# A change to a kernel

A Trainium2 kernel in raw Bass. Each change is traced through the code before it is run; then its result is given, and at the end why.

## The inputs

From the reference program:

~~~python
D_MODEL = 1024
BATCH = 1
SEQ = 256
DEPTH = 2
GRID_W = 64
CTX_LEN = 256
NA_HEAD_DIM = 64
NA_HEADS = (D_MODEL // 2) // NA_HEAD_DIM
NA_WIDTH = NA_HEADS * NA_HEAD_DIM
NA_KH = 8
NA_KW = 16
ML_HEAD_DIM = 128
ML_HEADS = (D_MODEL // 2) // ML_HEAD_DIM
ML_WIDTH = ML_HEADS * ML_HEAD_DIM
ML_CHUNK = 128
ML_GATE_CAP = 15.0
AB_IN_WIDTH = 3 * NA_WIDTH + 4 * ML_WIDTH + 4 * ML_HEADS
RW_HEAD_DIM = 64
RW_HEADS = D_MODEL // RW_HEAD_DIM
RW_DECAY_LORA = 64
RW_AAA_LORA = 64
RW_GATE_LORA = 160
RW_GN_EPS = 64e-5
D_FF = 4 * D_MODEL
ROPE_BASE = 10000.0
NORM_EPS = 1e-6
N_EVEN = (DEPTH + 1) // 2
N_ODD = DEPTH // 2
BLOCK = 128
D_FF_2 = 2816
EPS = 1e-6
SB_HEADS = 8
SB_HEAD_DIM = 64
SB_WIDTH = SB_HEADS * SB_HEAD_DIM
SG_GROUPS = 8
SG_GROUP_DIM = 64
SG_WIDTH = SG_GROUPS * SG_GROUP_DIM
SG_CHUNK = 128
EVEN_IN = 3 * SB_WIDTH + 2 * SG_WIDTH
EVEN_MIX = SB_WIDTH + SG_WIDTH
MLA_HEADS = 16
MLA_NOPE = 64
MLA_ROPE = 32
MLA_QK = MLA_NOPE + MLA_ROPE
MLA_V = 64
MLA_Q_LORA = 512
def setup_inputs(seed=0):
    out = dict(first_inputs(seed))
    for name, value in second_inputs(seed + 1).items():
        if name != "x":
            out[name + "_2"] = value
    return out
def setup_inputs(seed=0):
    import zlib
    import numpy as np
    out = dict(_drawn_inputs(seed))
    spreads = {}
    factors = {'na_q_norm': 8.0,
     'na_k_norm': 8.0,
     'na_rpb': 8.0,
     'ml_head_norm': 8.0,
     'rw_w1': 8.0,
     'rw_w2': 8.0,
     'rw_a0': 7.715,
     'rw_lnx_w': 6.427,
     'rw_lnx_b': 8.0,
     'ffn_pre_norm_2': 5.851,
     'mix_norm_2': 4.069,
     'sgu_ln_gain_2': 8.0,
     'sgu_ln_bias_2': 8.0,
     'mla_q_lora_gain_2': 8.0,
     'mla_kv_lora_gain_2': 8.0,
     'mla_q_gain_2': 8.0,
     'mla_k_gain_2': 8.0,
     'xmem_norm_2': 8.0,
     'xmem_mem_norm_2': 8.0,
     'xmem_q_gain_2': 8.0,
     'xmem_k_gain_2': 8.0,
     'ffn_post_norm_2': 7.003}
    for name, (base, spread) in spreads.items():
        noise = np.random.default_rng([zlib.crc32(name.encode()), seed]).standard_normal(out[name].shape)
        drawn = base * np.exp(spread * noise) if base else spread * noise
        out[name] = jnp.asarray(drawn.astype(out[name].dtype))
    for name, factor in factors.items():
        out[name] = (out[name] * factor).astype(out[name].dtype)
    return out
~~~

## The kernel

This version passes the check below. Parts that the changes do not touch are left out, as marked.

~~~python
from contextlib import ExitStack
from itertools import chain
import numpy as np
import concourse.bass as bass
from concourse import mybir
ALU = mybir.AluOpType
ACT = mybir.ActivationFunctionType
F32 = mybir.dt.float32
F32R = mybir.dt.float32r
I32 = mybir.dt.int32
AX = mybir.AxisListType
P = 128
# ... lines 13 to 83 left out
    def wait_ge(self, sem, value):
        if self.passed.get(sem.name, 0) < value:
            self.eng.wait_ge(sem, value)
            self.passed[sem.name] = value
def bidir_dual_stack(nc, a, out, scratch_mod, scratch_rpb, noted):
    const_at, n_const = constant_columns()
    with ExitStack() as ctx:
        def sb(name, shape, dt=F32):
            return ctx.enter_context(nc.sbuf_tensor(name, shape, dt))
        sems, count, now, stages, own, tiles = {}, {}, {}, {}, {}, {}
        def sem(name):
            if name not in sems:
                sems[name] = ctx.enter_context(nc.semaphore(name))
            return sems[name]
        def stage(side, name):
            stages[side.name] = name
# ... lines 100 to 104 left out
        def up(side, event=None):
            name = f"{stages[side.name]}_by_{side.name}"
            own[side.name] = (add(name, 1, event), count[name])
            return own[side.name][0], 1
# ... lines 109 to 112 left out
        def when(event):
            if noted is None:
                return sem("uncounted"), 1
            name, value = noted[event]
            return sem(name), value
# ... lines 118 to 183 left out
        def plan_ada(layer, n0, ns):
            for n in range(n0, n0 + ns):
                plan((f"ada{layer}", n, 0), a["ada_w"][layer], KT, 512 * n, 512)
# ... lines 187 to 250 left out
        def raw_view(name):
            return ring[:, slab_at[name] % RING, :].rearrange("p (k n) -> p k n", k=8)
        def low_view(name):
# ... lines 254 to 256 left out
        def high_act(act, name, halves=(0, 1)):
# ... lines 258 to 262 left out
            for h in halves:
                k = slice(4 * h, min(4 * h + 4, rows))
                nc.scalar.copy(high_view(name)[:, k, :], raw_view(name)[:, k, :]).then_inc(*up(act, ("high", name, h)))
        def low_dve(dve, name, h):
            stage(dve, "split")
            k = slice(4 * h, min(4 * h + 4, slab_rows(name)))
            dve.wait_ge(*when(("high", name, h)))
            nc.vector.tensor_tensor(low_view(name)[:, k, :], raw_view(name)[:, k, :],
                                    high_view(name).bitcast(F32)[:, k, :], ALU.subtract)\
                .then_inc(*up(dve, ("low", name, h)))
# ... lines 273 to 279 left out
        def parts(name):
            high, low = high_view(name), low_view(name)
            return ((high, 0), (high, 1), (low, 0))
        def rows3_pe(pe, name, lhs, kt, n_total, banks, tiles=(0, 1), first=0, key=None, hidden=None):
            stage(pe, "rows")
            for n in range(first, n_total // 512):
                for k0 in range(0, kt, 8):
                    w = (name, n, k0 // 8)
                    nk = min(8, kt - k0)
                    for t in range(2):
# ... lines 290 to 292 left out
                        for k in range(nk):
# ... lines 294 to 297 left out
                            if k % 4 == 0:
                                pe.wait_ge(*when(("low", w, k // 4)))
# ... lines 300 to 424 left out
        def norm_out_act(act, key):
# ... lines 426 to 430 left out
            for k in range(KT):
# ... lines 432 to 441 left out
                if dest is not None:
                    ins.then_inc(*up(act, (key, "high", k)))
# ... lines 444 to 447 left out
        def norm_out_dve(dve, key):
# ... lines 449 to 451 left out
            for k in range(KT):
# ... lines 453 to 463 left out
                elif shift is None:
                    dve.wait_ge(*when((key, "high", 2 * b + 1)))
                    ins = nc.vector.scalar_tensor_tensor(dest[1][:, k, :], src_, scale[:, k:k + 1],
                                                         dest[0].bitcast(F32)[:, k, :], ALU.mult, ALU.subtract)
                else:
                    dve.wait_ge(*when((key, "high", 2 * b + 1)))
# ... lines 470 to 473 left out
                    ins = nc.vector.tensor_tensor(dest[1][:, k, :], full, dest[0].bitcast(F32)[:, k, :], ALU.subtract)
# ... lines 475 to 515 left out
        def first_mod_dve(dve):
# ... lines 517 to 529 left out
            def low_x(k):
                dve.wait_ge(*when(("first high", k)))
                nc.vector.tensor_tensor(hT_parts[:, k, :], hT[:, k, :], ab_high_x.bitcast(F32)[:, k, :], ALU.subtract)\
                    .then_inc(*up(dve, ("first", "low", k)))
# ... lines 534 to 538 left out
        def first_high_act(act):
            stage(act, "norm")
            for k in range(KT):
                act.wait_ge(*when(("first", k)))
                nc.scalar.copy(ab_high_x[:, k, :], hT[:, k, :]).then_inc(*up(act, ("first high", k)))
# ... lines 544 to 620 left out
        def bias_pool(pool):
            stage(pool, "bias")
            pool.wait_ge(*when(("dma", "rpb")))
            pool.wait_ge(*when(("ada", "full", 0)))
            nc.gpsimd.dma_start(scratch_rpb, pad.unsqueeze(1).to_broadcast([56, 64, 127]))\
                .then_inc(landing("rpb rows"), 16)
            pool.wait_ge(*when(("dma", "rpb rows")))
            for r in range(4):
                qt, r2 = divmod(r, 2)
                nc.gpsimd.dma_start(nab[64 * r2:64 * r2 + 64, qt, :, :, :].rearrange("p a b c -> p (a b) c"), bass.AP(tensor=scratch_rpb.tensor, offset=(3 - r) * 8 * 64 * 127 + 63,
                                  ap=[[126, 64], [64 * 127, 32], [1, 64]]))\
                    .then_inc(landing("bias"), 16)
            pool.wait_ge(*when(("dma", "bias")))
            pool.wait_ge(*when(("dma", "const rest")))
            nc.gpsimd.tensor_tensor(
                nab.rearrange("p a b c d -> p (a b c) d"),
                nab.rearrange("p a b c d -> p (a b c) d"),
                cst("window_add").unsqueeze(1).to_broadcast([P, 64, 64]), ALU.add).then_inc(*up(pool, "bias ready"))
            pool.wait_ge(*latest(pool))
        def ada_bias_pool(pool, part):
            layer, n0, ns, base = ADA_PARTS[part]
            for v in range(2):
                nc.gpsimd.dma_start(adab[base + v:base + 4 * ns:4, :],
                                    a["ada_b"][layer, 512 * n0:512 * (n0 + ns)].rearrange("(i f) -> i f", f=512))\
                    .then_inc(landing(f"ada_b {part}"), 16)
        def late_bias_pool(pool):
            stage(pool, "bias")
            layer, n0, ns, base = ADA_PARTS[2]
            pool.wait_ge(*when(("mod", "turned", 0)))
            nc.gpsimd.memset(adab[base:base + 4 * ns, :], 0.0).then_inc(*up(pool))
            pool.wait_ge(*latest(pool))
            ada_bias_pool(pool, 2)
        def setup_pe(pe):
            pe.wait_ge(*when(("dma", "const")))
            for i, (rows, ev) in enumerate(((ROWS_A, "vec_a"), (ROWS_B, "vec_b"))):
                pe.wait_ge(*when(("dma", ev)))
                pe.wait_ge(*bank(i, ("vec", i)))
                n = rows["rows"]
                nc.tensor.transpose(psum[:, i, 0:n], sc[0:n, i, 0:P], ident[0:n, 0:n]).then_inc(*up(pe, ("vec", "turned", i)))
        def setup_dve(dve):
            for i, (col, rows) in enumerate(((colA, ROWS_A), (colB, ROWS_B))):
                dve.wait_ge(*when(("vec", "turned", i)))
                n = rows["rows"]
                nc.vector.tensor_copy(col[:, 0:n], psum[:, i, 0:n]).then_inc(*up(dve, ("read", ("vec", i))))
                dve.wait_ge(*latest(dve))
        def setup_act(act):
            act.wait_ge(*when(("read", ("vec", 1))))
            act.wait_ge(*when("csil zero"))
            for i, name in enumerate(("c", "c_ctx")):
                nc.scalar.activation(silu[:, :, i], colB[:, ROWS_B[name]:ROWS_B[name] + 8], ACT.Silu).then_inc(*up(act))
                act.wait_ge(*latest(act))
            nc.scalar.copy(csil_parts[:, :, 28:30], silu).then_inc(*up(act, "silu high"))
        def silu_low_dve(dve):
            stage(dve, "setup")
            dve.wait_ge(*when("silu high"))
            nc.vector.tensor_tensor(csil_parts[:, :, 30:32], silu, csil[:, :, 28:30], ALU.subtract)\
                .then_inc(*up(dve, "silu c"))
        ADA_PARTS = ((0, 0, 4, 0), (0, 4, 8, 32), (1, 0, 4, 0), (1, 4, 8, 64))
        ADA_BANK = (2, 6, 7, 0)
        ADA_FIRST = (None, 0, 32, 48)
        def ada_slab(g):
            return ("ada0", 4 + g // 4, 0) if g < 32 else ("ada1", g // 4 - 8, 0)
        def ada_quarter(view, g):
            return view(ada_slab(g))[:, 2 * (g % 4):2 * (g % 4) + 2, :]
        def ada_high_at(g):
            return area(1024 * (g % 4) if g < 48 else (16400, 20496)[g % 2], 2, 512, rounded=True)
        def ada_high_act(act, g):
            held = stages[act.name]
            stage(act, "ada_split")
            act.wait_ge(*when(("slab", slab_at[ada_slab(g)])))
            if g < 4:
                act.wait_ge(*when(("qk", "turned", 7)))
            elif g < 48:
                act.wait_ge(*when(("ada quarter", g - 4)))
            elif g < 50:
                act.wait_ge(*when("gate columns full"))
            else:
                act.wait_ge(*when(("ada quarter", g - 2)))
            nc.scalar.copy(ada_high_at(g), ada_quarter(raw_view, g)).then_inc(*up(act, ("ada high", g)))
            stage(act, held)
        def ada_low_dve(dve, g):
            held = stages[dve.name]
            stage(dve, "ada_split")
            dve.wait_ge(*when(("ada high", g)))
# ... lines 705 to 717 stand in the diff
            return 3 * (u + 1) // 2 - 3 * u // 2
        def ada_matmuls(pe, part):
            layer, n0, ns, base = ADA_PARTS[part]
            rows = psum[0:4 * ns, ADA_BANK[part], :]
            stage(pe, "ada")
            pe.wait_ge(*bank(ADA_BANK[part], ("ada", part)))
            pe.wait_ge(*when("silu c"))
            pe.wait_ge(*when(("dma", f"ada_b {part}")))
            pe.wait_ge(*when(("dma", "const")))
            at = slice(base, base + 4 * ns)
            nc.tensor.matmul(rows, ident[at, at], adab[at, :], start=True, stop=False)
            for i in range(ns):
                name = (f"ada{layer}", n0 + i, 0)
                live = slice(28 - 4 * i, 28 - 4 * i + 4 * ns)
                for q in range(4):
                    stage(pe, "ada")
                    last = i == ns - 1 and q == 3
                    if part == 0:
                        s = slab(pe, name)
                        for k in (2 * q, 2 * q + 1):
                            ins = nc.tensor.matmul(rows, csil[:, k, live], s[:, k, :], start=False, stop=last and k == 7)
                    else:
                        g = ADA_FIRST[part] + 4 * i + q
                        pe.wait_ge(*when(("ada low", g)))
                        high, low = ada_high_at(g), ada_quarter(low_view, g)
                        for j in range(2):
                            for w in (high, low):
                                ins = nc.tensor.matmul(rows, csil_parts[:, 2 * q + j, live], w[:, j, :], start=False,
                                                       stop=last and j == 1 and w is low)
                    if part or q == 3:
                        ins.then_inc(*up(pe, ("ada", "full", part) if last else None))
                        here = (f"ada_by_{pe.name}", count[f"ada_by_{pe.name}"])
                        if part:
                            now[("ada quarter", g)] = here
                        if q == 3:
                            now[("used", slab_at[name])] = here
                    yield
        def fill(pe, queue, n):
            held = stages[pe.name]
            for _ in range(n):
                next(queue, None)
            stage(pe, held)
        def ada_rows_act(act, part):
            stage(act, "ada")
            layer, n0, ns, base = ADA_PARTS[part]
            act.wait_ge(*when(("ada", "full", part)))
            nc.scalar.copy(adab[base:base + 4 * ns, :], psum[0:4 * ns, ADA_BANK[part], :])\
                .then_inc(*up(act, ("read", ("ada", part))))
            also(("ada", "rows", part), ("read", ("ada", part)))
        def ada_turn_pe(pe, part, b):
            stage(pe, "ada")
            layer, n0, ns, base = ADA_PARTS[part]
            at = slice(base, base + 4 * ns)
            pe.wait_ge(*when(("ada", "rows", part)))
            pe.wait_ge(*bank(b, ("mod", part)))
            for j in range(4):
                ins = nc.tensor.matmul(psum[:, b, 2 * ns * j:2 * ns * j + 2 * ns], adab[at, P * j:P * j + P],
                                       cst("pairsum")[at, 0:2 * ns], start=True, stop=True)
            ins.then_inc(*up(pe, ("mod", "turned", part)))
        def ada_sum_pe(pe, part, b):
            stage(pe, "ada")
            layer, n0, ns, base = ADA_PARTS[part]
            at = slice(base, base + 4 * ns)
            pe.wait_ge(*bank(b, ("sum", part)))
            nc.tensor.matmul(psum[0:2 * ns, b, :], cst("pairsum")[at, 0:2 * ns], adab[at, :], start=True, stop=True)\
                .then_inc(*up(pe, ("sum", "full", part)))
        def ada_sum_act(act, part, b):
            stage(act, "ada")
            layer, n0, ns, base = ADA_PARTS[part]
            act.wait_ge(*when(("sum", "full", part)))
            nc.scalar.copy(adab[base:base + 2 * ns, :], psum[0:2 * ns, b, :]).then_inc(*up(act, ("read", ("sum", part))))
            also(("ada", "sums", part), ("read", ("sum", part)))
        def ada_turn_dve(dve, part, b):
            stage(dve, "ada")
            layer, n0, ns, base = ADA_PARTS[part]
            dve.wait_ge(*when(("mod", "turned", part)))
            src = psum[:, b, 0:8 * ns].rearrange("p (j i v) -> p v i j", j=4, v=2)
            for v in range(2):
                at = 48 * v + 4 * n0
                ins = nc.vector.tensor_copy(modcol[:, layer, at:at + 4 * ns].rearrange("p (i j) -> p i j", j=4), src[:, v])
                ins.then_inc(*up(dve, ("read", ("mod", part)) if v else None))
            dve.wait_ge(*latest(dve))
        def ada_store_pool(pool, part):
            stage(pool, "ada")
            layer, n0, ns, base = ADA_PARTS[part]
            pool.wait_ge(*when(("ada", "sums", part)))
# ... lines 804 to 827 left out
        def ab_raw(n, h):
            v = raw_view(("ab_in", n, 0))
            return v[:, :, P:2 * P] if n == 7 else v[:, 4 * h:4 * h + 4, :]
        def ab_low(n, h):
            v = low_view(("ab_in", n, 0))
            return v[:, :, P:2 * P] if n == 7 else v[:, 4 * h:4 * h + 4, :]
        def ab_high_at(n, h):
            if n == 7:
                return low_view(("ab_in", 7, 0))[:, :, 2 * P:3 * P]
            return ab_high[h]
        def ab_high_act(act, n, h):
# ... lines 839 to 844 left out
            nc.scalar.copy(ab_high_at(n, h), ab_raw(n, h)).then_inc(*up(act, ("ab high", n, h)))
        def ab_low_dve(dve, n, h):
            stage(dve, "ab_split")
            dve.wait_ge(*when(("ab high", n, h)))
            nc.vector.tensor_tensor(ab_low(n, h), ab_raw(n, h), ab_high_at(n, h).bitcast(F32), ALU.subtract)\
                .then_inc(*up(dve, ("ab low", n, h)))
        def ab_pad_dve(dve):
            stage(dve, "ab_split")
            dve.wait_ge(*when(("slab", slab_at[("ab_in", 7, 0)])))
            v = raw_view(("ab_in", 7, 0))
# ... lines 855 to 859 left out
        def ab_in_pe(pe):
            stage(pe, "ab")
            for i, n in enumerate(AB_ORDER):
                for h in range(1 if n == 7 else 2):
                    pe.wait_ge(*when(("ab low", n, h)))
                    high, low = ab_high_at(n, h), ab_low(n, h)
                    if n == 7:
                        pe.wait_ge(*bank(4, "gates"))
                        for k in range(KT):
                            for j, (w, y) in enumerate(((high, ab_high_x), (high, hT_parts), (low, ab_high_x))):
# ... lines 870 to 875 left out
                    for k in range(4 * h, 4 * h + 4):
                        if i == 0:
                            pe.wait_ge(*when(("first", "low", k)))
                        for t in range(4):
# ... lines 880 to 883 left out
                            for j, (w, y) in enumerate(((high, ab_high_x), (high, hT_parts), (low, ab_high_x))):
# ... lines 885 to 1026 left out
        def att_dve(dve, key, units, scale, probs=True, after_first=(), mem_after={}, rows=None, split=None):
# ... lines 1028 to 1070 left out
            for step, i in unit_tick(len(units), maximum, normalise):
# ... lines 1072 to 1075 left out
                if step is normalise and split is not None:
                    for g in split(i):
                        ada_low_dve(dve, g)
# ... lines 1079 to 1120 left out
        def out_high_act(act, name, k, n):
            held = stages[act.name]
            act.wait_ge(*latest(act))
            stage(act, "out")
            nc.scalar.copy(out_high[:, k:k + n, :], hT[:, k:k + n, 0:256]).then_inc(*up(act, (name, "high", k + n - 1)))
            for j in range(n - 1):
                also((name, "high", k + j), (name, "high", k + n - 1))
            stage(act, held)
        def out_low_dve(dve, name, k, n=1):
            held = stages[dve.name]
            stage(dve, "out")
            dve.wait_ge(*when((name, "high", k + n - 1)))
            nc.vector.tensor_tensor(hT_parts[:, k:k + n, 0:256], hT[:, k:k + n, 0:256],
                                    out_high.bitcast(F32)[:, k:k + n, :], ALU.subtract)\
# ... lines 1135 to 1137 left out
            stage(dve, held)
# ... lines 1139 to 1218 left out
        def decay_dve(dve):
# ... lines 1220 to 1225 left out
            for z in range(2):
                for t in range(4):
                    s = slice(P * t, P * t + P)
                    nc.vector.tensor_tensor_scan(scan_view(gb[0:4, z, s], z), mlD[0:4, 0, 0:128],
                                                        scan_view(gl[0:4, z, s], z), 0.0, ALU.add, ALU.subtract).then_inc(*up(dve))
                    dve.wait_ge(*latest(dve))
            for z in range(2):
                nc.vector.scalar_tensor_tensor(gi[0:4, z, :], capped[2 * z], 15.0, gb[0:4, z, :],
                                                      ALU.mult, ALU.subtract).then_inc(*up(dve))
                dve.wait_ge(*latest(dve))
            for j in range(4):
                for z in range(2):
# ... lines 1238 to 1247 left out
                    nc.vector.tensor_scalar(gw[0:4, z, s], gi[0:4, z, s], gm[0:4, z, last:last + 1], None,
                                                   ALU.subtract).then_inc(*up(dve))
                    dve.wait_ge(*latest(dve))
                    nc.vector.tensor_scalar(gv[0:4, z, s], gm[0:4, z, s], m0, None, ALU.subtract).then_inc(*up(dve))
# ... lines 1252 to 1282 left out
            dve.wait_ge(*latest(dve))
        def rope_pool(pool):
            stage(pool, "rope")
            for event in [("read", ("ab_in", n, t)) for n in (3, 4) for t in range(2)]:
                pool.wait_ge(*when(event))
            for t in range(4):
                pool.wait_ge(*when(("ab_in", "full", 6, t)))
            for y in (qb, kb):
                for t in range(2):
                    v = y[:, t, :].rearrange("p (h c u f) -> p h c u f", h=4, c=2, u=2)
                    c = cst("cos2d")[:, 64 * t:64 * t + 64].rearrange("p (c f) -> p c f", c=2)
                    s = cst("sin2d")[:, 64 * t:64 * t + 64].rearrange("p (c f) -> p c f", c=2)
                    tmp = [hT[:, 4 + j, 0:256].rearrange("p (h c f) -> p h c f", h=4, c=2) for j in range(4)]
                    for c_ in range(2):
                        for j, (half_, w) in enumerate(((0, c), (1, s), (0, s), (1, c))):
                            nc.gpsimd.tensor_tensor(tmp[j][:, :, c_, :], v[:, :, c_, half_, :],
                                                           w[:, c_, :].unsqueeze(1).to_broadcast([P, 4, 32]), ALU.mult).then_inc(*up(pool))
                            pool.wait_ge(*latest(pool))
                        nc.gpsimd.tensor_tensor(v[:, :, c_, 0, :], tmp[0][:, :, c_, :], tmp[1][:, :, c_, :],
                                                       ALU.subtract).then_inc(*up(pool))
                        pool.wait_ge(*latest(pool))
                        nc.gpsimd.tensor_tensor(v[:, :, c_, 1, :], tmp[2][:, :, c_, :], tmp[3][:, :, c_, :],
                                                       ALU.add).then_inc(*up(pool, ("roped", t)))
                        pool.wait_ge(*latest(pool))
            nc.gpsimd.memset(vb[:, :, :, 128:129], 1.0).then_inc(*up(pool, "v ones"))
            pool.wait_ge(*latest(pool))
        def mlT_pe(pe):
            stage(pe, "mlT")
            pe.wait_ge(*when(("roped", 1)))
            for event in [("read", ("ab_in", n, t)) for n in (3, 4) for t in range(4)]:
                pe.wait_ge(*when(event))
            for i in range(8):
                pe.wait_ge(*bank(4 + i % 4, ("mlT", i)))
                for h in range(4):
                    ins = nc.tensor.transpose(psum[:, 4 + i % 4, P * h:P * h + P],
                                              (qb, kb)[i % 2][:, i // 2, P * h:P * h + P], ident)
                ins.then_inc(*up(pe, ("mlT", "full", i)))
        def mlT_act(act):
            stage(act, "mlT")
            act.wait_ge(*when(("qk", "turned", 7)))
            act.wait_ge(*when(("ada", "full", 2)))
            for i in range(8):
                act.wait_ge(*when(("mlT", "full", i)))
                nc.scalar.copy((qbT, kbT)[i % 2][:, :, P * (i // 2):P * (i // 2) + P],
                                      psum[:, 4 + i % 4, :].rearrange("p (f t) -> p f t", f=4)).then_inc(*up(act, ("read", ("mlT", i))))
        def ml_pe(pe, queue):
            stage(pe, "ml")
            pe.wait_ge(*when(("read", ("mlT", 7))))
            pe.wait_ge(*when("v ones"))
            sel = cst("select4").rearrange("p (h m) -> p h m", h=4)
            for h in range(4):
                pe.wait_ge(*bank(1, ("ml", "S", h)))
                for t in range(4):
                    ins = nc.tensor.matmul(psum[:, 1, P * t:P * t + P], kbT[:, h, P * t:P * t + P],
                                           qbT[:, h, P * t:P * t + P], start=True, stop=True)
                ins.then_inc(*up(pe, ("ml", "S full", h)))
                for z in range(2):
                    pe.wait_ge(*bank(2 + z, ("ml", "M", h, z)))
                    nc.tensor.matmul(psum[:, 2 + z, :], sel[0:4, h, :], gm[0:4, z, :], start=True, stop=True).then_inc(*up(pe, ("ml", "M full", h, z)))
                for j in range(4):
                    for z in range(2):
                        t = ORDER[z][j]
                        i = 4 * h + j
                        b = 4 + z + 2 * (j % 2)
                        s = slice(P * t, P * t + P)
                        pe.wait_ge(*bank(b, ("ml", "P", i, z)))
                        if j == 0:
                            pe.wait_ge(*when(("ml", "W", h, z)))
                            pe.wait_ge(*when(("ml", "K", h, z)))
                        nc.tensor.matmul(psum[:, b, 0:129], mlW[:, z, s], vb[:, t, h, :], start=True, stop=True)
                        nc.tensor.matmul(psum[:, b, 258:387], mlK[:, z, s], vb[:, t, h, :], start=True, stop=True)
                        pe.wait_ge(*when(("ml", "state", i, z)))
                        nc.tensor.matmul(psum[:, b, 129:258], qbT[:, h, s], mlC[:, z, :], start=True, stop=True).then_inc(*up(pe, ("ml", "P full", i, z)))
                        fill(pe, queue, 1)
        def ml_act(act):
            stage(act, "ml")
            for h in range(4):
                for z in range(2):
                    act.wait_ge(*when(("ml", "D", h, z)))
                    nc.scalar.activation(mlD[:, z, :], mlD[:, z, :], ACT.Exp, scale=-1.0).then_inc(*up(act, ("ml", "E", h, z)))
                    act.wait_ge(*latest(act))
                for g in range(48 + 8 * h, 56 + 8 * h):
                    ada_high_act(act, g)
                if h == 0:
                    cat_high_act(act)
                    stage(act, "ml")
            for half_ in range(2):
                ab_out_high_act(act, 0, half_)
        def ml_pool(pool):
            stage(pool, "ml")
            pool.wait_ge(*when("v ones"))
            pool.wait_ge(*when(("read", "gate columns")))
            pool.wait_ge(*when(("roped", 1)))
            for h in range(4):
                for z in range(2):
                    if h:
                        pool.wait_ge(*when(("ml", "P full", 4 * h - 1, z)))
                    for t in range(4):
# ... lines 1381 to 1388 stand in the diff
            for h in range(4):
                for z in range(2):
                    dve.wait_ge(*when(("ml", "M full", h, z)))
                    for t in range(4):
                        nc.vector.tensor_scalar(mlD[:, z, P * t:P * t + P], psum[:, 2 + z, P * t:P * t + P],
                                                       mlc[:, 0, z, t, h:h + 1], 0.0, ALU.subtract, ALU.max).then_inc(*up(dve, ("ml", "D", h, z)))
                    also(("read", ("ml", "M", h, z)), ("ml", "D", h, z))
                for z in range(2):
                    dve.wait_ge(*when(("ml", "E", h, z)))
                    dve.wait_ge(*when(("ml", "S full", h)))
                    if h:
                        dve.wait_ge(*when(("ml", "P full", 4 * h - 1, z)))
                    nc.vector.tensor_tensor(mlD[:, z, :].rearrange("p (t s) -> p t s", t=4),
                                                   mlD[:, z, :].rearrange("p (t s) -> p t s", t=4),
                                                   mask[z].unsqueeze(1).to_broadcast([P, 4, P]), ALU.mult).then_inc(*up(dve))
                    dve.wait_ge(*latest(dve))
                    nc.vector.tensor_tensor(mlW[:, z, :], psum[:, 1, :], mlD[:, z, :], ALU.mult).then_inc(*up(dve, ("ml", "W", h, z)))
                    dve.wait_ge(*latest(dve))
                    nc.vector.memset(mlC[:, z, :], 0.0).then_inc(*up(dve, ("ml", "state", 4 * h, z)))
                    dve.wait_ge(*latest(dve))
                also(("read", ("ml", "S", h)), ("ml", "W", h, 1))
                for j in range(4):
                    for z in range(2):
# ... lines 1412 to 1417 stand in the diff
                        y, den = mlY[:, z, :], stat[:, 128 + z:129 + z]
                        dve.wait_ge(*when(("ml", "P full", i, z)))
                        if j < 3:
                            nc.vector.scalar_tensor_tensor(mlC[:, z, :], mlC[:, z, :], dec[:, h, z, t:t + 1],
                                                                  psum[:, b, 258:387], ALU.mult, ALU.add).then_inc(*up(dve, ("ml", "state", i + 1, z)))
                            dve.wait_ge(*latest(dve))
                        nc.vector.tensor_scalar(y, psum[:, b, 129:258], mlc[:, 2, z, t, h:h + 1], None, ALU.mult).then_inc(*up(dve))
                        dve.wait_ge(*latest(dve))
                        nc.vector.tensor_tensor(y, psum[:, b, 0:129], y, ALU.add).then_inc(*up(dve, ("read", ("ml", "P", i, z))))
                        dve.wait_ge(*latest(dve))
                        nc.vector.tensor_scalar(den, y[:, 128:129], -1.0, mlc[:, 3, z, t, h:h + 1],
                                                       ALU.mult, ALU.max).then_inc(*up(dve))
                        dve.wait_ge(*latest(dve))
                        nc.vector.tensor_tensor(den, den, y[:, 128:129], ALU.max).then_inc(*up(dve))
                        dve.wait_ge(*latest(dve))
                        nc.vector.reciprocal(den, den).then_inc(*up(dve))
                        dve.wait_ge(*latest(dve))
                        seen_first = ORDER[0].index(t) < ORDER[1].index(t) or (ORDER[0].index(t) == ORDER[1].index(t))
                        first = (z == 0) if seen_first else (z == 1)
                        if first:
                            nc.vector.tensor_scalar(hs[:, t, h, :], y[:, 0:128], den, None, ALU.mult).then_inc(*up(dve))
                            dve.wait_ge(*latest(dve))
                        else:
                            nc.vector.scalar_tensor_tensor(hs[:, t, h, :], y[:, 0:128], den, hs[:, t, h, :],
                                                                  ALU.mult, ALU.add).then_inc(*up(dve, ("ml", "h", i, z)))
                            dve.wait_ge(*latest(dve))
                for k in ((0,), (1, 2), (3,), ())[h]:
                    cat_low_dve(dve, k)
                stage(dve, "ml")
        def merge_dve(dve):
            stage(dve, "merge")
            for t in range(4):
                nc.vector.tensor_tensor(sc[:, t % 2, :].rearrange("p (h d) -> p h d", h=4), hs[:, t], hs[:, t],
                                               ALU.mult).then_inc(*up(dve))
                dve.wait_ge(*latest(dve))
                nc.vector.tensor_reduce(stat[:, 16 + 4 * t:20 + 4 * t],
                                               sc[:, t % 2, :].rearrange("p (h d) -> p h d", h=4), AX.X, ALU.add).then_inc(*up(dve, ("merge", "squares")))
                dve.wait_ge(*latest(dve))
            dve.wait_ge(*when(("merge", "rstd")))
            for t in range(4):
                nc.vector.tensor_tensor(hs[:, t], hs[:, t],
                                               stat[:, 16 + 4 * t:20 + 4 * t].unsqueeze(2).to_broadcast([P, 4, P]), ALU.mult).then_inc(*up(dve))
                dve.wait_ge(*latest(dve))
                nc.vector.tensor_tensor(hs[:, t], hs[:, t], so[:, t, :].rearrange("p (h d) -> p h d", h=4),
                                               ALU.mult).then_inc(*up(dve, ("merge", "gated", t)))
                dve.wait_ge(*latest(dve))
            for t in range(4):
                dve.wait_ge(*when(("merge high", t)))
                for h in range(4):
                    at = ROWS_A["head_norm"] + h
                    nc.vector.scalar_tensor_tensor(hT_parts[:, 4 + h, P * t:P * t + P], psum[:, t, P * h:P * h + P],
                                                   colA[:, at:at + 1], cat_high[1].bitcast(F32)[:, h, P * t:P * t + P],
                                                   ALU.mult, ALU.subtract).then_inc(*up(dve, ("merge low", t)))
                also(("read", ("merge", t)), ("merge low", t))
        def merge_act(act):
            stage(act, "merge")
            for t in range(4):
                act.wait_ge(*when(("merge", "turned", t)))
                for h in range(4):
                    at = ROWS_A["head_norm"] + h
                    nc.scalar.activation(cat_high[1][:, h, P * t:P * t + P], psum[:, t, P * h:P * h + P], ACT.Copy,
                                         scale=colA[:, at:at + 1]).then_inc(*up(act, ("merge high", t)))
        def merge_pool(pool):
            stage(pool, "merge")
            pool.wait_ge(*when(("merge", "squares")))
            nc.gpsimd.tensor_scalar(stat[:, 16:32], stat[:, 16:32], 1.0 / 128, EPS, ALU.mult, ALU.add).then_inc(*up(pool))
            pool.wait_ge(*latest(pool))
            nc.gpsimd.tensor_tensor(stat[:, 16:32], stat[:, 16:32], half[:, 0:16], ALU.pow).then_inc(*up(pool, ("merge", "rstd")))
            pool.wait_ge(*latest(pool))
        def merge_pe(pe):
            stage(pe, "merge")
            for t in range(4):
                pe.wait_ge(*when(("merge", "gated", t)))
                pe.wait_ge(*bank(t, ("merge", t)))
                for h in range(4):
                    ins = nc.tensor.transpose(psum[:, t, P * h:P * h + P], hs[:, t, h, :], ident)
                ins.then_inc(*up(pe, ("merge", "turned", t)))
        def gated_rows_dve(dve, name, tiles, banks, gates, tags, norm={}):
            stage(dve, "gated")
            for event in [("dma", tag) for tag in tags]:
# ... lines 1498 to 1516 left out
        def cat_high_act(act):
            stage(act, "cat")
            act.wait_ge(*when(("mlT", "full", 7)))
            nc.scalar.copy(cat_high[0], hT[:, 0:4, :]).then_inc(*up(act, "cat high"))
        def cat_low_dve(dve, k):
            stage(dve, "cat")
            dve.wait_ge(*when("cat high"))
            nc.vector.tensor_tensor(hT_parts[:, k, :], hT[:, k, :], cat_high[0].bitcast(F32)[:, k, :], ALU.subtract)\
                .then_inc(*up(dve, ("cat low", k)))
        def ab_out_half(view, n, h):
            return view(("ab_out", n, 0))[:, 4 * h:4 * h + 4, :]
        def ab_out_high_act(act, n, h):
            stage(act, "ab_out split")
            act.wait_ge(*when(("slab", slab_at[("ab_out", n, 0)])))
            act.wait_ge(*when("gate columns full"))
            if (n, h) == (1, 0):
                act.wait_ge(*when(("ml", "M full", 3, 1)))
            if (n, h) == (1, 1):
                act.wait_ge(*when(("ml", "W", 3, 1)))
            nc.scalar.copy(ab_out_high[n, h], ab_out_half(raw_view, n, h)).then_inc(*up(act, ("ab_out high", n, h)))
        def ab_out_low_dve(dve, n, h):
            stage(dve, "ab_out split")
            dve.wait_ge(*when(("ab_out high", n, h)))
            nc.vector.tensor_tensor(ab_out_half(low_view, n, h), ab_out_half(raw_view, n, h),
                                    ab_out_high[n, h].bitcast(F32), ALU.subtract).then_inc(*up(dve, ("ab_out low", n, h)))
        def ab_out_pe(pe, n, h):
            stage(pe, "ab_out")
            pe.wait_ge(*when(("ab_out low", n, h)))
            high, low = ab_out_high[n, h], ab_out_half(low_view, n, h)
            for t in range(4):
# ... lines 1547 to 1549 left out
                else:
                    pe.wait_ge(*when(("merge low", t)))
                tile = slice(P * t, P * t + P)
                for k in range(4):
                    if h == 0:
                        pe.wait_ge(*when(("cat low", k)))
                    y, z = cat_high[h][:, k, tile], hT_parts[:, 4 * h + k, tile]
                    for i, (l, r) in enumerate(((y, high), (z, high), (y, low))):
# ... lines 1558 to 1568 left out
        def mlp_pe(pe, name, src, tiles, key):
            stage(pe, "mlp")
            for kind, n, g in MLP_ORDER:
                w = (f"{name}_{kind}", n, g)
                if kind == "up":
                    for unit in (2 * n, 2 * n + 1):
                        b = unit % 4
                        pe.wait_ge(*bank(b, (name, unit)))
                        for j in range(2):
                            at = 256 * (unit % 2) + P * j
                            for k in range(KT):
                                pe.wait_ge(*when(((key, "part"), k)))
                                if k % 4 == 0:
                                    pe.wait_ge(*when(("low", w, k // 4)))
# ... lines 1583 to 1591 left out
                else:
                    for t in range(2):
# ... lines 1594 to 1596 left out
                        for k in range(8):
                            pe.wait_ge(*when((name, "hidden", 4 * g + k // 2)))
                            if k % 4 == 0:
                                pe.wait_ge(*when(("low", w, k // 4)))
# ... lines 1601 to 1628 left out
        def mlp_dve(dve, name, following=()):
            names = mlp_slabs(name)
            low_slabs(dve, names[len(AHEAD[name]):2])
            for m, (kind, n, g) in enumerate(MLP_ORDER):
                if kind == "up":
                    stage(dve, "mlp")
                    for unit in (2 * n, 2 * n + 1):
                        g_, at = unit // 4, 2 * (unit % 4)
                        t = sc[:, unit % 2, :]
                        high, low = [v[:, at:at + 2, :].rearrange("p a b -> p (a b)") for v in hid_groups[g_ % 2]]
# ... lines 1639 to 1644 left out
                        nc.vector.tensor_copy(high, t).then_inc(*up(dve))
                        dve.wait_ge(*latest(dve))
                        nc.vector.tensor_tensor(low, t, high.bitcast(F32), ALU.subtract)\
# ... lines 1648 to 1735 left out
        def mix_dve(dve):
            h = hTf.rearrange("p (g t) -> p g t", t=256)
            def shift(half):
# ... lines 1739 to 1746 left out
                nc.vector.scalar_tensor_tensor(ss, ss, 0.5, hh, ALU.mult, ALU.subtract).then_inc(*up(dve))
# ... lines 1748 to 1990 left out
        def prep_dve(dve, f, tick):
# ... lines 1992 to 2016 left out
            if tick in (2, 5):
# ... lines 2018 to 2020 left out
                nc.vector.tensor_tensor(t[2], t[3], t[0], ALU.subtract).then_inc(*up(dve, ("decay sums", f, z)))
# ... lines 2022 to 2457 left out
        def swiglu_pe(pe, key):
            stage(pe, "swiglu")
            for n in range(11):
                w = (key + "_gu", n, 0)
                for part in range(2):
                    b = 2 * (n % 2) + part
                    pe.wait_ge(*bank(b, (key, "gu", n, part)))
                    for j in range(2):
                        at = 256 * part + P * j
                        for k in range(KT):
                            pe.wait_ge(*when(((key, "part"), k)))
                            if k % 4 == 0:
                                pe.wait_ge(*when(("low", w, k // 4)))
# ... lines 2471 to 2491 left out
        def swiglu_dve(dve, key, following=(), norm=None):
            names = ffn_slabs(key)
            low_slabs(dve, names[len(AHEAD[key]):2])
            for n in range(11):
# ... lines 2496 to 2499 left out
                high, low = [v[:, 2 * n:2 * n + 2, :].rearrange("p a b -> p (a b)") for v in hid_parts]
# ... lines 2501 to 2503 left out
                nc.vector.tensor_copy(high, t).then_inc(*up(dve))
                dve.wait_ge(*latest(dve))
                nc.vector.tensor_tensor(low, t, high.bitcast(F32), ALU.subtract).then_inc(*up(dve, (key, "hidden", n)))
# ... lines 2507 to 2538 left out
        def even_in_pe(pe):
            stage(pe, "even")
            for n in range(2):
                w = ("sbg_in", n, 0)
                for j in range(4):
                    pe.wait_ge(*bank(j, ("sbg", n, j)))
                    for k in range(KT):
                        pe.wait_ge(*when((("mix0", "part"), k)))
                        if k % 4 == 0:
                            pe.wait_ge(*when(("low", w, k // 4)))
# ... lines 2549 to 2582 left out
        def even_gate_dve(dve):
# ... lines 2584 to 2603 left out
            for t in range(2):
                nc.vector.tensor_scalar(eg[:, t, :], eg[:, t, :], m[:, t:t + 1], None, ALU.subtract).then_inc(*up(dve))
# ... lines 2606 to 2657 left out
        def stick_act(act):
# ... lines 2659 to 2672 left out
            def out(i):
# ... lines 2674 to 2679 left out
                if i in (6, 8, 10, 12):
                    n, half_ = divmod(i // 2 - 3, 2)
                    high_act(act, ("sbg_out", n, 0), (half_,))
# ... lines 2683 to 2749 left out
        def angles_dve(dve):
# ... lines 2751 to 2763 left out
            nc.vector.tensor_scalar(n, n, 12582912.0, None, ALU.subtract).then_inc(*up(dve))
# ... lines 2765 to 2834 left out
        def mla_dve(dve):
# ... lines 2836 to 2880 left out
            for y in range(2):
                for t in range(2):
# ... lines 2883 to 2900 left out
                    nc.vector.tensor_tensor(x1, tmp[0], tmp[1], ALU.subtract).then_inc(*up(dve))
# ... lines 2902 to 3040 left out
        def _(eng):
# ... lines 3042 to 3044 left out
            ada = [ada_matmuls(pe, part) for part in range(4)]
            fill(pe, ada[0], 8)
            first_turn_pe(pe, "L0a")
            fill(pe, ada[0], 4)
            first_turn_pe(pe, "C0a")
            fill(pe, ada[0], 4)
            fill(pe, ada[0], 1)
# ... lines 3052 to 3054 left out
            ada_next = chain(ada[1], ada[2])
# ... lines 3056 to 3063 left out
            ml_pe(pe, ada[3])
            fill(pe, ada[3], 1)
# ... lines 3066 to 3118 left out
        def _(eng):
# ... lines 3120 to 3141 left out
            ab_out_high_act(act, 1, 0)
            merge_act(act)
            ab_out_high_act(act, 1, 1)
# ... lines 3145 to 3238 left out
        def _(eng):
# ... lines 3240 to 3254 left out
            for g in ada_ahead(13):
                ada_low_dve(dve, g)
# ... lines 3257 to 3264 left out
            for half_ in range(2):
                ab_out_low_dve(dve, 1, half_)
# ... lines 3267 to 3438 left out
~~~

## The check

Each version is built for the chip and then run in the instruction-level simulator with its race detector on. The run must end, and the outputs must be finite and agree with the reference within bounds. A version can fail by a data race, a semaphore race, a deadlock, NaN or inf, wrong values, a read of memory that it has not written, or a refusal by the build. The simulator fills memory that was never written with NaN and refuses most reads of bytes that still belong to an earlier tile.

## Change 1, to the kernel above

~~~diff
--- before.py
+++ after.py
@@ -705,13 +705,6 @@
             nc.vector.tensor_tensor(ada_quarter(low_view, g), ada_quarter(raw_view, g),
                                     ada_high_at(g).bitcast(F32), ALU.subtract).then_inc(*up(dve, ("ada low", g)))
             stage(dve, held)
-        def ada_low_pool(pool, g):
-            held = stages[pool.name]
-            stage(pool, "ada_split")
-            pool.wait_ge(*when(("ada high", g)))
-            nc.gpsimd.tensor_tensor(ada_quarter(low_view, g), ada_quarter(raw_view, g),
-                                    ada_high_at(g).bitcast(F32), ALU.subtract).then_inc(*up(pool, ("ada low", g)))
-            stage(pool, held)
         def ada_ahead(u):
             return range(min(48, 3 * u // 2 + 4), min(48, 3 * (u + 1) // 2 + 4))
         def ada_each(u):
@@ -1381,8 +1374,6 @@
                         nc.gpsimd.tensor_scalar(mlK[:, z, P * t:P * t + P], kb[:, t, P * h:P * h + P],
                                                         mlc[:, 1, z, t, h:h + 1], None, ALU.mult).then_inc(*up(pool, ("ml", "K", h, z)))
                         pool.wait_ge(*latest(pool))
-                for g in range(48 + 8 * h, 56 + 8 * h):
-                    ada_low_pool(pool, g)
         def ml_dve(dve):
             stage(dve, "ml")
             mask = (cst("st_fwd"), cst("st_bwd"))
@@ -1412,6 +1403,7 @@
                         t = ORDER[z][j]
                         i = 4 * h + j
                         b = 4 + z + 2 * (j % 2)
+                        ada_low_dve(dve, 48 + 8 * h + 2 * j + z)
                         if h == 3 and z == 0 and j >= 2:
                             ab_out_low_dve(dve, 0, j - 2)
                             stage(dve, "ml")
~~~

### Trace

1. Hunks in order.
 - Hunk 1 deletes `ada_low_pool`, which produced ("ada low", g) on the Pool queue.
 - Hunk 2 deletes its loop in `ml_pool`, `range(48 + 8 * h, 56 + 8 * h)`, after the mlK work of each head.
 - Hunk 3 adds `ada_low_dve(dve, 48 + 8 * h + 2 * j + z)` inside the (j, z) loop of `ml_dve`, ahead of `ab_out_low_dve(dve, 0, j - 2)`. It touches the low view of a slab quarter, the raw view, the two high slots at 16400 and 20496, and the DVE `ada_split` semaphore.

2. Coverage. For h=0, the pairs (0,0), (0,1), ... (3,1) give g = 48, 49, ... 55. For h=1 they give 56..63, and h=3 gives 72..79. Each g in 48..79 appears once, so every ("ada low", g) still has one producer.

3. Operands. The subtraction reads SBUF only and has the shape the Pool one had. DVE already runs this helper for g below 48. `stage(dve, held)` restores "ml", so the later `up(dve, ...)` names stay right. The mlK chain keeps its own `latest(pool)` waits, and no wait but those on ("ada high", g) is lost with the Pool loop.

4. Data order. The added subtraction waits on ("ada high", g). The PE waits on ("ada low", g) before it reads both the high slot and the low view. ACT rewrites the slot for g only after ("ada quarter", g-2). Slot 16400 therefore goes 48, quarter 48 done, 50. A race on these slots is closed by `act.wait_ge(*when(("ada quarter", g - 2)))`.

5. Does the new DVE wait block at the start? At h=0, j=0, DVE needs high 48 and 49. ACT issues them after E(0,0) and E(0,1), which need only D from DVE, issued earlier, and the wait on "gate columns full". PE runs one quarter after each ("ml", "P full", i, z) through `fill(pe, queue, 1)`. The quarter after P(i, z) is g = 48 + 2i + z.

6. Middle trip, h=1, j=2, z=0: g=60, i=6. Low 60 needs high 60, which needs quarter 58. Quarter 58 follows P full(5,0), and that needs state(5,0), issued by DVE at j=0. It also needs low 58, issued at (j=1, z=0). All of these lie earlier in the DVE program, so the trip closes. At the head change, low 64 needs quarter 62, which needs low 62 from h=1, j=3, z=0, also earlier.

7. Last head, h=3. The extra line is `if h == 3 and z == 0 and j >= 2: ab_out_low_dve(dve, 0, j - 2)`. At j=2, z=0, DVE issues low 76 and then enters `ab_out_low_dve(dve, 0, 0)`, whose first act is `dve.wait_ge(*when(("ab_out high", 0, 0)))`. Where is that event issued by ACT? In `ml_act` it comes after the whole h loop: `for half_ in range(2): ab_out_high_act(act, 0, half_)`. ACT must therefore first get through `ada_high_act` for g=72..79.

8. Follow ACT from there. High 76 needs quarter 74, and high 77 needs quarter 75; both have their lows issued at j=1. High 78 needs quarter 76: low 76 is issued, and P full(14,0) needs state(14,0), set at j=1. High 79 waits for ("ada quarter", 77).

9. Can PE finish quarter 77? It follows P full(14,1), whose state(14,1) was set at j=1, z=1. Bank 5 for P(14,1) last held P(12,1), read at j=0. PE then reaches `pe.wait_ge(*when(("ada low", 77)))`. With hunk 3, low 77 is 48 + 24 + 4 + 1, issued by DVE at j=2, z=1, one trip after the point where DVE is held.

10. The ring is closed. DVE (j=2, z=0) waits for ab_out high (0,0), which ACT issues behind high 79. High 79 waits for quarter 77 on PE, which waits for low 77, which sits behind the DVE wait. Could `passed` skip a wait? `if self.passed.get(sem.name, 0) < value` skips only values already reached by that engine, and the `ada_by_pe` count for quarter 77 is above every earlier one. The quarter's value is recorded by `now[("ada quarter", g)] = here`, so it is the true one. Before the change Pool issued low 77 with no tie to ab_out, so DVE could sit in its wait harmlessly.

11. Is it schedule-dependent? Each engine takes its waits in program order and no link depends on timing. The Trainium skill's page on debugging hangs names an unsatisfiable set of semaphore waits as a usual cause of a hang.

12. Weighing: coverage, operand legality and slot reuse close, while the cycle at h=3, j=2 is certain on every schedule and comes before any output is complete. The forecast is a deadlock.

Verdict before the run: it deadlocks (chance of passing: 3 in 100).

### Result

The version deadlocked.

~~~text
DeadlockException: Deadlock detected!
simulate(): machine quiescent with 54 timeline(s) still parked — deadlock:
  core 0 I-122: parked on SemWait { wait: SyncWait { sync_type: semaphore, id: 106, ant_name: Some("ada_by_pe"), wait_mode: sem_ge_imm, wait_value: Some(88), wait_reg: None }, receive_overhead_ns: 0 }
  core 0 I-21243: parked on SemWait { wait: SyncWait { sync_type: semaphore, id: 106, ant_name: Some("ada_by_pe"), wait_mode: sem_ge_imm, wait_value: Some(86), wait_reg: None }, receive_overhead_ns: 8 }
  core 0 I-2322: parked on SemWait { wait: SyncWait { sync_type: semaphore, id: 139, ant_name: Some("ada_split_by_dve"), wait_mode: sem_ge_imm, wait_value: Some(78), wait_reg: None }, receive_overhead_ns: 29 }
[cut]
~~~

## Trying a fix

Step 10 found it: `ada_split_by_dve` 78 is PE's wait for low 77, `ada_by_pe` 86 ACT's for quarter 77; 88 is likely a slab load; the rest is cut. Low 77 must precede DVE's `ab_out_low_dve(dve, 0, 0)`; moving that call to z=1 keeps every low on DVE.

~~~diff
--- before.py
+++ after.py
@@ -1405,5 +1405,5 @@
                         b = 4 + z + 2 * (j % 2)
                         ada_low_dve(dve, 48 + 8 * h + 2 * j + z)
-                        if h == 3 and z == 0 and j >= 2:
+                        if h == 3 and z == 1 and j >= 2:
                             ab_out_low_dve(dve, 0, j - 2)
                             stage(dve, "ml")
~~~

At j=2, z=1 DVE issues low 77 before it waits. P full(14,1) needs only state(14,1), so quarter 77, high 79 and ab_out high (0,0) can follow. The second call at j=3 comes after low 79. Both calls stay in order, so counts and memory are unchanged. The remaining risk is a race exposed by losing Pool's waits on the ada highs, in lines left out; it looks small. Chance of passing: 88 in 100.

The patched version passed the check.

The pass confirms that DVE's waits now close; the patched version was not run on a chip. The patch cures the ring and keeps the move; each ab_out low of slab 0 is issued one z trip later. "Low 77 must precede" holds only under ACT's order: `ml_act` is another place. "P full(14,1) needs only state(14,1)" omits P(14,0), quarter 76 and bank 5's read. The slab load is a guess at left-out lines.

## Why change 1 failed

An engine that waits for another's event must already have issued every instruction of its own on which that event depends, directly or through other engines. Here the tail loop of `ml_act` puts ("ab_out high", 0, 0) behind high 79, so the rule takes in low 77. Before the change `ada_low_pool` issued that low on a queue without this wait. By the code, every link is a semaphore wait or one engine's program order, so a chip would be expected to hang as well.

The trace in hindsight. The forecast was right. Steps 7 to 10 decided it, and step 9's low 77 agrees with the parked value. That value also supports step 3's claim that DVE runs the helper for g below 48, whose call sites are partly left out.

Step 4's wait on quarter g-2 covers g of 50 and up; 48 and 49 wait on "gate columns full", whose producer is left out, and step 5 leans on it too. Step 12's "comes before any output is complete" rests on left-out lines. The failing run settles that PE reached the low 77 wait. The patched version's pass supports coverage, operand legality and slot reuse as steps 2 to 4 read them.

To carry over. When work moves from one engine's queue to another, list the waits already in the receiving queue and those that the inserted instructions bring, and check that none of them depends, directly or through other engines, on an instruction that comes later in that queue.
